# A change to a kernel

A Trainium2 kernel in Tile for eight cores. Each change is traced through the code before it is run; then its result is given, and at the end why.

## The inputs

From the reference program:

~~~python
D_MODEL = 1024
BATCH = 1
SEQ = 512
DEPTH = 2
LRU_WIDTH = D_MODEL
LRU_BLOCKS = 8
LRU_BLOCK = LRU_WIDTH // LRU_BLOCKS
CONV_WIDTH = 4
LRU_C = 8.0
FOX_HEADS = 16
FOX_HEAD_DIM = D_MODEL // FOX_HEADS
FOX_WIDTH = FOX_HEADS * FOX_HEAD_DIM
FOX_BLOCK = 128
MLSTM_HEADS = 8
MLSTM_HEAD_DIM = D_MODEL // MLSTM_HEADS
MLSTM_WIDTH = MLSTM_HEADS * MLSTM_HEAD_DIM
MLSTM_CHUNK = 64
N_BRANCHES = 3
PEER_HEADS = 8
PEER_TOPK = 16
N_KEYS = 128
N_EXPERTS = N_KEYS * N_KEYS
PEER_QDIM = 256
PEER_HALF = PEER_QDIM // 2
PEER_BLOCK = 64
NORM_EPS = 1e-6
IN_SIZES = (LRU_WIDTH, 3 * FOX_WIDTH, FOX_HEADS, 3 * MLSTM_WIDTH, 2 * MLSTM_HEADS, MLSTM_WIDTH, N_BRANCHES * D_MODEL)
IN_COLS = LRU_WIDTH + 3 * FOX_WIDTH + FOX_HEADS + 3 * MLSTM_WIDTH + 2 * MLSTM_HEADS + MLSTM_WIDTH + N_BRANCHES * D_MODEL
kernel_name = 'hybrid_rglru_fox_mlstm_peer'
~~~

The reference program's inputs, by name, type and shape, before any split over the cores:

~~~text
x: bfloat16 [1, 512, 1024]
norm1_w: bfloat16 [2, 1024]
w_in: bfloat16 [2, 1024, 11296]
lru_conv_w: bfloat16 [2, 4, 1024]
lru_conv_b: bfloat16 [2, 1024]
lru_wa: bfloat16 [2, 8, 128, 128]
lru_ba: bfloat16 [2, 1024]
lru_wx: bfloat16 [2, 8, 128, 128]
lru_bx: bfloat16 [2, 1024]
lru_lambda: bfloat16 [2, 1024]
fox_fgate_b: bfloat16 [2, 16]
mlstm_igate_b: bfloat16 [2, 8]
mlstm_fgate_b: bfloat16 [2, 8]
mlstm_norm_w: bfloat16 [2, 1024]
merge_gate_b: bfloat16 [2, 3072]
w_br_lru: bfloat16 [2, 1024, 1024]
w_br_fox: bfloat16 [2, 1024, 1024]
w_br_mlstm: bfloat16 [2, 1024, 1024]
w_out: bfloat16 [2, 1024, 1024]
norm2_w: bfloat16 [2, 1024]
peer_wq: bfloat16 [2, 1024, 2048]
peer_subkeys1: bfloat16 [2, 128, 128]
peer_subkeys2: bfloat16 [2, 128, 128]
peer_u: bfloat16 [2, 16384, 1024]
peer_v: bfloat16 [2, 16384, 1024]
final_norm_w: bfloat16 [1024]
~~~

## The kernel

This version passes the check below. Parts that the changes do not touch are left out, as marked.

~~~python
from contextlib import ExitStack
import concourse.bass as bass
from concourse import mybir
from concourse.kernels.custom_comms.mesh import tile_mesh_allgather_device, tile_mesh_alltoall_device
BF = mybir.dt.bfloat16
F16 = mybir.dt.float16
F32 = mybir.dt.float32
U32 = mybir.dt.uint32
ALU = mybir.AluOpType
AF = mybir.ActivationFunctionType
AX = mybir.AxisListType
G8 = [list(range(8))]
EPS = 1e-6
NEG = -3.0e38
C3 = ("core_a", "core_b", "hbm")
def input_shard_spec():
    return {
        "lru_conv_w": (None, None, C3),
        "lru_conv_b": (None, C3),
        "lru_wa": (None, C3, None, None),
        "lru_ba": (None, C3),
        "lru_wx": (None, C3, None, None),
# ... lines 23 to 31 left out
def kernel(tc, ins, outs):
    nc = tc.nc
    V, A, PE, GP, SP = nc.vector, nc.scalar, nc.tensor, nc.gpsimd, nc.sync
    pid = SP.partition_id()
    pidv = V.partition_id()
    NLE, EXPT, GELU = "natural_log_exp_and_others", "exp_and_others", "gelu_apprx_tanh_and_others"
    HF = [slice(0, 32), slice(32, 64)]
    with (
# ... lines 40 to 43 left out
        tc.tile_pool(name="dr", bufs=1, space=bass.MemoryType.DRAM) as dp,
        tc.manual_schedule(engines={mybir.EngineType.PE, mybir.EngineType.Activation, mybir.EngineType.SP}),
    ):
        def mm_ps(name, dt=F32):
            return pp.tile([128, 512 if dt == F32 else 1024], dt, name=name, tag="mm")
        def sm_ps(name, dt=F32):
            return pp.tile([128, 512 if dt == F32 else 1024], dt, name=name, tag="sm")
        BUFS = {"E1": 3, "P": 2, "PT": 2, "Et": 2}
        def tl(name, shape, dt, tag):
            return ap_.tile(list(shape), dt, name=name, tag=tag, bufs=BUFS.get(tag, 1))
        def big(name, shape=(128, 8, 1024), dt=BF):
            return wp.tile(list(shape), dt, name=name, tag="big", bufs=5)
        def after(dma, inst):
            tc.add_manual_dep(dma.ins, inst.ins.name,
                              mybir.DependencyInfo(mybir.DependencyClass.Sync, mybir.DependencyReason.SCHED_ONLY),
                              reason="order")
        def preload(s):
            A.preload_act_table_set(s)
# ... lines 62 to 70 left out
        rows = cp.tile([128, 128], BF, name="rows")
# ... lines 72 to 74 left out
        SEG = dict(lru=0, fq=1024, fk=2048, fv=3072, mq=4112, mk=5136, mv=6160, mo=7200,
                   g0=8224, g1=9248, g2=10272)
        WO = {s: i * 128 for i, s in enumerate(("lru", "fq", "fk", "mq", "mk", "mo", "g0", "g1", "g2", "fv", "mv", "g"))}
        def load_win(l):
            wt = wp.tile([128, 8 * 1568], BF, name=f"win{l}", tag="win")
# ... lines 80 to 85 left out
            wgl = cp.tile([128, 8, 32], BF, name=f"wgl{l}", tag="wgl")
            def ld(s, m):
                d = SP.dma_start(out=v[s], in_=wl[:, :, bass.ds(SEG[s] + pid * 128, 128)])
                if m is not None:
                    after(d, m)
            def first(m=None):
                for o, c in ((0, 4096), (16, 7184)):
                    d = SP.dma_start(out=wgl[:, :, o:o + 16], in_=wl[:, :, c:c + 16])
                    if m is not None:
                        after(d, m)
                ld("lru", m)
                ld("fq", m)
                for a, nme in enumerate(("lru_wa", "lru_wx")):
                    SP.dma_start(out=wax[:, a, :], in_=ins[nme][l, 0])
                if l:
                    for s in ("fk", "fv", "mv"):
                        ld(s, m)
            V.memset(v["g"], 0.0)
            def gate_cols():
                wg = v["g"]
                for c, off in ((0, bass.ds(2 * pidv, 1)), (32, bass.ds(1 + 2 * pidv, 1)),
                               (64, bass.ds(24 + pidv, 1)), (96, bass.ds(16 + pidv, 1))):
                    V.tensor_copy(wg[:, :, c:c + 3], wgl[:, :, off].broadcast_to([128, 8, 3]))
            def rest(m=None, j=0):
                for s in (("mq", "mk", "mo"), ("g0", "g1", "g2"))[j] if l else ("fk", "mq", "mk", "fv", "mv", "mo", "g0", "g1", "g2"):
                    ld(s, m)
# ... lines 112 to 124 left out
        gbb = cp.tile([128, 2], BF, name="gbb")
# ... lines 126 to 129 left out
        identh = cp.tile([128, 128], F16, name="identh")
        identb = cp.tile([128, 128], BF, name="identb")
# ... lines 132 to 135 left out
        onesb = cp.tile([128, 128], BF, name="onesb")
        V.memset(onesb[:], 1.0)
        maskb = cp.tile([128, 128], F16, name="maskb")
# ... lines 139 to 141 left out
        mask01 = cp.tile([128, 128], F16, name="mask01")
# ... lines 143 to 145 left out
        iota = cp.tile([128, 128], F16, name="iota")
# ... lines 147 to 152 left out
        self_ = cp.tile([128, 3, 128], BF, name="selrows")
# ... lines 154 to 158 left out
        selcol = cp.tile([128, 2], BF, name="selcol")
# ... lines 160 to 163 left out
        one11 = cp.tile([128, 1], F32, name="one11")
        V.memset(one11[:], 1.0)
        epsc = cp.tile([128, 1], F32, name="epsc")
        V.memset(epsc[:], EPS)
        oms = cp.tile([128, 128], BF, name="oms")
        V.memset(oms[:], 1.0 / 1024)
        identf = cp.tile([128, 128], F32, name="identf")
        V.tensor_copy(identf[:], identh[:])
        tiny = cp.tile([128, 1], F32, name="tiny")
        V.memset(tiny[:], 1e-37)
        mk = cp.tile([128, 4], F32, name="mk")
# ... lines 175 to 177 left out
        diag = cp.tile([128, 128], BF, name="diag")
        ones256 = onesb[:, 0:1].broadcast_to([128, 256])
        PTV = (0, 2, 3)
        def bass_pair(t, base):
            return [t[:, base:base + 128], t[:, base + 256:base + 384]]
        ssq = cp.tile([128, 12], F32, name="ssq")
        junk = tl("junk", [128, 2, 1024], BF, "D4")
        def stat(i):
            if i % 2 == 0:
                A.activation(junk[:, 0, :], x_sb[:, i, :], AF.Square, accum_out=ssq[:, i:i + 1])
            else:
                V.tensor_tensor_reduce(junk[:, 1, :], x_sb[:, i, :], x_sb[:, i, :], 1.0, 0.0, ALU.mult, ALU.add,
                                       ssq[:, i:i + 1])
        def scale(i):
            A.activation(ssq[:, 4 + i:5 + i], ssq[:, i:i + 1], AF.Ln, bias=epsc[:], scale=1.0 / 1024)
            A.activation(ssq[:, 8 + i:9 + i], ssq[:, 4 + i:5 + i], AF.Exp, scale=-0.5)
            V.tensor_scalar(xs[:, i, :], x_sb[:, i, :], ssq[:, 8 + i:9 + i], None, ALU.mult)
# ... lines 195 to 197 left out
        with tc.manual_schedule(engines={mybir.EngineType.DVE}):
# ... lines 199 to 207 left out
            cols = cp.tile([128, 128], F32, name="cols")
# ... lines 209 to 225 left out
            gb = cp.tile([128, 2], F32, name="gb")
            A.copy(gb[:], gbb[:])
            half = cp.tile([128, 16], F32, name="half")
# ... lines 229 to 235 left out
            lamt = cp.tile([128, 12], F32, name="lamt")
# ... lines 237 to 242 left out
            kk = cp.tile([128, 4], F32, name="kk")
            V.tensor_scalar(kk[:, 0:2], lamt[:, 8:10], 4.0, None, ALU.mult)
            V.tensor_scalar(kk[:, 2:4], lamt[:, 8:10], -4.0, None, ALU.mult)
            tsel = cp.tile([128, 16], F32, name="tsel")
            V.tensor_reduce(tsel[:], sel[:, :, :, 0], axis=AX.X, op=ALU.add)
            tselh = cp.tile([128, 16], F16, name="tselh")
            V.tensor_copy(tselh[:], tsel[:])
            hmask = cp.tile([128, 8], F32, name="hmask")
            V.tensor_reduce(hmask[:], sel[:, :, :, 0].rearrange("p t h -> p h t"), axis=AX.X, op=ALU.add)
        taps = cp.tile([128, 2, 4, 128], F16, name="taps")
# ... lines 253 to 255 left out
        xT = cp.tile([128, 8, 64], F32, name="xT")
        def own_x():
            xop = sm_ps("xop", BF)
            for k in range(8):
                PE.transpose(xop[:, k * 64:(k + 1) * 64], xo[:, k * 128:(k + 1) * 128], identb[0:64, 0:64])
            V.tensor_copy(xT[:].rearrange("p k t -> p (k t)"), xop[:, 0:512])
        class Rms:
            def __init__(self, wcol, out, sl=slice(0, 64)):
                self.wcol, self.out, self.sl, self.n = wcol, out, sl, sl.stop - sl.start
            def pre(self, ks=slice(0, 8)):
                n, sl = self.n, self.sl
                if ks.start == 0:
                    self.sq = tl("sq", [128, 8, 64], BF, "mhh")
                    self.xw = tl("xw", [128, 8, 64], F32, "mh")
                A.activation(self.sq[:, ks, 0:n], xT[:, ks, sl], AF.Square)
                V.tensor_tensor(self.xw[:, ks, 0:n], xT[:, ks, sl],
                                self.wcol[:, ks].unsqueeze(2).broadcast_to([128, ks.stop - ks.start, n]), ALU.mult)
            def mm(self):
                n = self.n
                ps = sm_ps("rms")
                for k in range(8):
                    PE.matmul(ps[:, 0:n], lhsT=oms[:], rhs=self.sq[:, k, 0:n], start=(k == 0), stop=(k == 7))
                rs = tl("rs", [128, 2, 64], F32, "rs")
                A.activation(rs[:, 0, 0:n], ps[:, 0:n], AF.Ln, bias=epsc[:])
                A.activation(rs[:, 1, 0:n], rs[:, 0, 0:n], AF.Exp, scale=-0.5)
                V.tensor_tensor(self.out, self.xw[:, :, 0:n], rs[:, 1:2, 0:n].broadcast_to([128, 8, n]), ALU.mult)
        UT = wp.tile([128, 16, 8, 128], BF, name="UT")
        def load_u(l, i):
            return SP.dma_start(out=UT[:, i].rearrange("p k e -> p (k e)"),
                                in_=ins["peer_u"][l][i * 128:(i + 1) * 128, :])
        class Ustream:
            def __init__(self, end, od):
                self.i, self.end, self.od = 0, end, od
            def go(self, n, eng=None):
                m = None
                for _ in range(n):
                    if self.i >= self.end:
                        return m
                    i = self.od[self.i]
                    utp = mm_ps("utp", BF)
                    for k in range(8):
                        m = PE.transpose(utp[:, k * 128:(k + 1) * 128], UT[:, i, k, :], identb[:])
                    on_v = i % 2 == 0 if eng is None else eng == "v"
                    (V.tensor_copy if on_v else A.copy)(UT[:, i].rearrange("p k e -> p (k e)"), utp[:])
                    self.i += 1
                return m
        def parts(t):
            return [t[:, o:o + 1536].rearrange("p (r s t) -> p r s t", r=8, s=3) for o in (0, 1536)]
        def a2a(o, i):
            tile_mesh_alltoall_device(tc, o.rearrange("p r s t -> p r (s t)"), i.rearrange("p r s t -> p r (s t)"),
                                      replica_groups=G8)
        class Mixer:
# ... lines 308 to 339 left out
            def proj(self, seg, h):
                ps = mm_ps("proj")
                for k in range(8):
                    m = PE.matmul(ps[:, 0:256], lhsT=self.w[seg][:, k, :], rhs=self.xnT[:, k, 256 * h:256 * h + 256],
                                  start=(k == 0), stop=(k == 7))
                self.last = m
                return ps[:, 0:256]
            def hs(self, h):
                return slice(256 * h, 256 * h + 256)
            def p_lru(self, h):
                A.copy(self.zp[:, 3 + 256 * h:259 + 256 * h], self.proj("lru", h))
            def p_g(self, h):
                A.activation(self.gz[:, self.hs(h)], self.proj("g", h), AF.Identity, bias=gb[:, self.l:self.l + 1])
            def p_fq(self, h):
                A.activation(self.fqT[:, self.hs(h)], self.proj("fq", h), AF.Copy, scale=0.125)
            def p_fk(self, h):
                V.tensor_copy(self.fkT[:, self.hs(h)], self.proj("fk", h))
            def p_mq(self, h):
                A.activation(self.mqT[:, self.hs(h)], self.proj("mq", h), AF.Copy, scale=128.0 ** -0.5)
            def p_mk(self, h):
                V.tensor_copy(self.mkT[:, self.hs(h)], self.proj("mk", h))
            def p_v(self, i):
                vps = mm_ps("vps")
                for k in range(8):
                    self.vm = PE.matmul(vps[:, 0:256], lhsT=self.xnT[:, k, i * 128:(i + 1) * 128], rhs=self.w["v"][:, k, :],
                              start=(k == 0), stop=(k == 7))
                V.tensor_copy(self.vx[:, i, 0:256], vps[:, 0:256])
            def slot(self, s, h):
                return (self.sA if s < 3 else self.sB)[:, :, s % 3, HF[h]]
            def tok(self, apx):
                return apx.rearrange("p (r j) -> p r j", r=8)
            def p_gate(self, b, h):
                A.activation(self.slot((1, 2, 5)[b], h), self.tok(self.proj(f"g{b}", h)), AF.Identity, bias=hgb(self.l, b), scale=0.5)
            def p_og(self, h):
                og = self.og[:, self.hs(h)]
                A.activation(og, self.proj("mo", h), AF.Tanh, scale=0.5)
                V.tensor_scalar(og, og, 1.0, hnw(self.l), ALU.add, ALU.mult)
            def g_chain(self, h):
                g, hs = self.grow, self.hs(h)
                gz = self.gz[:, hs]
                t = self.og[:, hs]
                A.activation(t, gz, AF.Abs)
                A.activation(t, t, AF.Exp, scale=-1.0)
                A.activation(t, t, AF.Ln, bias=one11[:])
                V.scalar_tensor_tensor(t, gz, 0.0, t, ALU.min, ALU.subtract)
                V.tensor_tensor_scan(g[:, 3, hs], ones256, t, 0.0 if h == 0 else g[:, 3, 255:256], ALU.mult, ALU.add)
            def g_fix(self, h):
                hs = self.hs(h)
                V.tensor_copy(self.grow[96:99, 3, hs], self.gz[96:99, hs])
                f, t = self.grow[:, 3, hs], self.og[:, hs]
                hm = self.lrx[:, hs].bitcast(BF)
                V.tensor_copy(hm[:, 0:256], f)
                V.scalar_tensor_tensor(t, hm[:, 0:256], mk[:, 2:3], f, ALU.mult, ALU.add)
                V.tensor_copy(hm[:, 256:512], t)
                V.scalar_tensor_tensor(self.cmb[:, hs], hm[:, 256:512], mk[:, 3:4], t, ALU.mult, ALU.add)
            def conv(self, h):
                cv = self.cv[h] = mm_ps("cv")
                for k in range(4):
                    PE.matmul(cv[:, 0:256], lhsT=taps[:, self.l, k, :], rhs=self.zp[:, k + 256 * h:k + 256 * h + 256],
                              start=(k == 0), stop=(k == 3))
            def lru_gates(self, h):
                hs = self.hs(h)
                A.activation(self.xch[:, hs], self.cv[h][:, 0:256], AF.Identity, bias=cvec(0, self.l))
                rp = self.rp[h] = mm_ps("rp")
                PE.matmul(rp[:, 0:256], lhsT=self.w["wa"], rhs=self.xch[:, hs], start=True, stop=True)
                PE.matmul(rp[:, 256:512], lhsT=self.w["wx"], rhs=self.xch[:, hs], start=True, stop=True)
            def lru_act(self, h):
                l, hs, lr, rp = self.l, self.hs(h), self.lr, self.rp[h]
                t3, l0, l1, l2 = self.lrx[:, hs], lr[:, 0, hs], lr[:, 1, hs], lr[:, 2, hs]
                A.activation(l0, rp[:, 0:256], AF.Tanh, bias=hba(l), scale=0.5)
                A.activation(l1, rp[:, 256:512], AF.Tanh, bias=hbx(l), scale=0.5)
                A.activation(l2, l0, AF.Exp, bias=kk[:, 2 + l:3 + l], scale=kk[:, 2 + l:3 + l])
                A.activation(l0, l0, AF.Tanh, bias=kk[:, l:l + 1], scale=kk[:, l:l + 1])
                V.tensor_tensor(t3, l2, l2, ALU.mult)
                V.scalar_tensor_tensor(t3, t3, 1.0, l0, ALU.add, ALU.mult)
                V.scalar_tensor_tensor(l1, l1, 1.0, self.xch[:, hs], ALU.add, ALU.mult)
            def lru_end(self, h):
                hs, lr, t3 = self.hs(h), self.lr, self.lrx[:, self.hs(h)]
                A.activation(t3, t3, AF.Ln, bias=tiny[:])
                A.activation(t3, t3, AF.Exp, scale=0.5)
                V.scalar_tensor_tensor(lr[:, 1, hs], lr[:, 1, hs], 0.5, t3, ALU.mult, ALU.mult)
                V.tensor_tensor_scan(lr[:, 0, hs], lr[:, 2, hs], lr[:, 1, hs], 0.0 if h == 0 else lr[:, 0, 255:256],
                                     ALU.mult, ALU.add)
            def lru_out(self, h):
                A.copy(self.slot(0, h), self.tok(self.lr[:, 0, self.hs(h)]))
            def m_eps(self, h):
                hs = self.hs(h)
                eps_ = sm_ps("eps_")
                PE.matmul(eps_[:, 0:256], lhsT=self_[:, 2, :], rhs=self.cmb[:, hs], start=True, stop=True)
                V.tensor_tensor_scan(self.Mb[:, hs], ones256, eps_[:, 0:256], 0.0 if h == 0 else self.Mb[:, 255:256],
                                     ALU.mult, ALU.max)
            def m_col(self, h):
                colp = sm_ps("colp")
                for jj in range(2):
                    j = 2 * h + jj
                    PE.matmul(colp[:, 4 * jj:4 * jj + 2], lhsT=self.cmb[:, j * 128:(j + 1) * 128], rhs=selcol[:],
                              start=True, stop=True)
                c = self.col[:, 2 * h:2 * h + 2, :]
                V.tensor_copy(c[:, :, 0:2], colp[:, 0:8].rearrange("p (j x) -> p j x", j=2)[:, :, 0:2])
                for jj in range(2):
                    V.tensor_tensor_reduce(diag[:], self.Mb[:, (2 * h + jj) * 128:(2 * h + jj + 1) * 128], identf[:], 1.0, 0.0,
                                           ALU.mult, ALU.add, c[:, jj, 2:3])
                V.tensor_tensor(c[:, :, 3], c[:, :, 1], c[:, :, 2], ALU.add)
                A.activation(c[:, :, 4], c[:, :, 3], AF.Exp, scale=-1.0)
            EB = {0: [(0, [(0, 0, 0), (1, 1, 256)], 384)],
                  1: [(384, [(0, 2, 0), (1, 2, 256)], 512), (896, [(2, 2, 0), (3, 3, 256)], 384)]}
            def epos(self, j, i):
                for base, blks, _ in self.EB[i // 2]:
                    for jj, q0, o in blks:
                        if jj == j:
                            return base + o + (i - q0) * 128
            def m_sp(self, h):
                for gi, (base, blks, n) in enumerate(self.EB[h]):
                    sp = self.sp[gi] = sm_ps("sp")
                    for j, q0, o in blks:
                        w = (2 * h + 2 - q0) * 128
                        PE.matmul(sp[:, o:o + w], lhsT=self.mkT[:, j * 128:(j + 1) * 128],
                                  rhs=self.mqT[:, q0 * 128:q0 * 128 + w], start=True, stop=True)
            def m_E(self, h):
                for gi, (base, blks, n) in enumerate(self.EB[h]):
                    Et = tl("Et", [128, 512], F32, "Et")
                    for j, q0, o in blks:
                        w = (2 * h + 2 - q0) * 128
                        A.activation(Et[:, o:o + w], self.Mb[:, q0 * 128:q0 * 128 + w], AF.Exp,
                                     bias=self.col[:, j, 0:1], scale=-1.0)
                    E = self.Em[:, base:base + n]
                    V.scalar_tensor_tensor(E, Et[:, 0:n], 1.0, self.sp[gi][:, 0:n], ALU.min, ALU.mult)
                    if h == 0 or gi == 1:
                        d = bass_pair(self.Em, base)
                        for x in d:
                            V.tensor_tensor(x, x, mask01[:], ALU.mult)
            def m_nps(self, h):
                if self.mh is None:
                    self.mh = tl("mh", [128, 4, 128], F32, "mh")
                mst, mh = self.mst, self.mh
                nps = sm_ps("nps")
                for ii in range(2):
                    i = 2 * h + ii
                    for j in range(i + 1):
                        e = self.epos(j, i)
                        PE.matmul(nps[:, 129 * ii:129 * ii + 129], lhsT=self.Em[:, e:e + 128], rhs=self.vx[:, j, 128:257],
                                  start=(j == 0), stop=(j == i))
                n3 = nps[:, 0:258].rearrange("p (i c) -> p i c", i=2)
                m2 = mst[:, 2 * h:2 * h + 2, :]
                V.scalar_tensor_tensor(m2[:, :, 1], n3[:, :, 128], -1.0, self.col[:, 2 * h:2 * h + 2, 4], ALU.mult, ALU.max)
                V.tensor_tensor(m2[:, :, 0], n3[:, :, 128], m2[:, :, 1], ALU.max)
                V.reciprocal(m2[:, :, 1], m2[:, :, 0])
                V.tensor_tensor(mh[:, 2 * h:2 * h + 2, :], n3[:, :, 0:128], m2[:, :, 1:2].broadcast_to([128, 2, 128]), ALU.mult)
                for i in (2 * h, 2 * h + 1):
                    V.bn_stats(mst[:, i, 2:8], mh[:, i, :])
                    V.bn_aggr(mst[:, i, 8:10], mst[:, i, 2:8])
            def m_ln(self, h):
                mst, mh, mr = self.mst, self.mh, self.mr
                A.activation(mr[:, 2 * h:2 * h + 2], mst[:, 2 * h:2 * h + 2, 9], AF.Ln, bias=epsc[:])
                A.activation(mr[:, 4 + 2 * h:6 + 2 * h], mr[:, 2 * h:2 * h + 2], AF.Exp, scale=-0.5)
                if self.mhh is None:
                    self.mhh = tl("mhh", [128, 4, 128], F16, "mhh")
                for i in (2 * h, 2 * h + 1):
                    V.tensor_scalar(self.mhh[:, i, :], mh[:, i, :], mst[:, i, 8:9], mr[:, 4 + i:5 + i],
                                    ALU.subtract, ALU.mult)
            def m_out(self, h):
                mtp = sm_ps("mtp", F16)
                for i in range(2):
                    PE.transpose(mtp[:, i * 128:(i + 1) * 128], self.mhh[:, 2 * h + i, :], identh[:])
                V.tensor_tensor(self.slot(4, h), self.tok(mtp[:, 0:256]), self.tok(self.og[:, self.hs(h)]), ALU.mult)
            def f_negc(self, h):
                hs = self.hs(h)
                ncp = sm_ps("ncp")
                for x in range(2):
                    PE.matmul(ncp[:, 256 * x:256 * x + 256], lhsT=self_[:, x, :], rhs=self.cmb[:, hs], start=True, stop=True)
                A.copy(self.negc[:, :, hs], ncp[:].rearrange("p (x t) -> p x t", x=2))
            def f_S(self, qt):
                n = (qt + 1) * 128
                fst = self.fst[:, qt]
                for x in range(2):
                    S = mm_ps("S")
                    hp = slice(64 * x, 64 * x + 64)
                    PE.matmul(S[:, 0:n], lhsT=self.fqT[hp, qt * 128:n], rhs=self.fkT[hp, 0:n], start=True, stop=False)
                    PE.matmul(S[:, n - 128:n], lhsT=identh[:], rhs=maskb[:], start=False, stop=True)
                    V.tensor_tensor_reduce(self.ss[:, x, 0:n], S[:, 0:n], self.negc[:, x, 0:n], 1.0, NEG, ALU.add, ALU.max,
                                           fst[:, 0, x:x + 1])
                V.tensor_scalar(fst[:, 1, :], fst[:, 0, :], -1.0, None, ALU.mult)
            def f_E(self, qt):
                n = (qt + 1) * 128
                fst = self.fst[:, qt]
                P = self.P[qt] = tl("P", [128, 2, 512], F16, "P")
                for x in range(2):
                    A.activation(P[:, x, 0:n], self.ss[:, x, 0:n], AF.Exp, bias=fst[:, 1, x:x + 1],
                                 accum_out=fst[:, 2, x:x + 1])
                V.reciprocal(fst[:, 0, :], fst[:, 2, :])
            def f_T(self, qt):
                n = (qt + 1) * 128
                ptp = sm_ps("ptp", F16)
                for x in range(2):
                    for j in range(qt + 1):
                        PE.transpose(ptp[:, x * n + j * 128:x * n + (j + 1) * 128], self.P[qt][:, x, j * 128:(j + 1) * 128],
                                     identh[:])
                PT = self.PT[qt] = tl("PT", [128, 1024], F16, "PT")
                (V.tensor_copy if qt in PTV else A.copy)(PT[:, 0:2 * n], ptp[:, 0:2 * n])
            def f_O(self, qt):
                n = (qt + 1) * 128
                op = sm_ps("op")
                for x in range(2):
                    for j in range(qt + 1):
                        PE.matmul(op[:, 64 * x:64 * x + 64], lhsT=self.PT[qt][:, x * n + j * 128:x * n + (j + 1) * 128],
                                  rhs=self.vx[:, j, 64 * x:64 * x + 64], start=(j == 0), stop=(j == qt))
                V.tensor_tensor(self.yb[:, qt, :].rearrange("p (x d) -> p x d", x=2),
                                op[:, 0:128].rearrange("p (x d) -> p x d", x=2),
                                self.fst[:, qt, 0, :].unsqueeze(2).broadcast_to([128, 2, 64]), ALU.mult)
            def f_Y(self, qt):
                ytp = sm_ps("ytp", F16)
                PE.transpose(ytp[:, 0:128], self.yb[:, qt, :], identh[:])
                r0 = 4 * (qt % 2)
                V.tensor_copy(self.sB[:, r0:r0 + 4, 0, HF[qt // 2]], ytp[:, 0:128].rearrange("p (r j) -> p r j", r=4))
            def send_first(self):
                l = self.l
                self.rA = tl(f"rcva{l}", [128, 8, 3, 64], F16, "rcva")[:]
                a2a(self.rA, self.sA)
                self.wq0 = wp.tile([128, 8, 1024], BF, name=f"wq0_{l}", tag="win")
            def whole(self, us):
                with tc.manual_schedule(engines={mybir.EngineType.DVE}):
                    seq(self, us, """lru0 g0 gch0 lru1 g1 fix0 gch1 fq0 fk0 ox mq0 mk0 conv0 eps0 v0 lrug0 negc0 conv1 fix1 v1
                        lrug1""")
                seq(self, us, """EXPT lact0 og0 S0 col0 sp0 E0 lact1 eps1 negc1 S1 mE0 fq1 T0 og1 E1 NLE lend0 fk1 mq1 nps0 O0 T1
                    lend1 mk1 Y0 col1 O1 ln0 v2 S2 sp1 Y1 v3 E2 mout0 lout0 S3 mE1 gate00 gate01 T2 E3 lout1
                    gate10 nps1 gate11 sendA T3 O2 O3 Y2 gate20 ldU Y3 ln1 gate21 mout1""")
            def part1(self, us, hook1, hook2):
                seq(self, us, "g0 lru0 fq0")
                hook1()
                seq(self, us, "gch0 fix0 conv0 fk0 v0")
                hook2()
                seq(self, us, "v1")
                self.dep = self.vm
                seq(self, us, """lrug0 mq0 mk0 gate00 eps0 negc0 EXPT lact0 og0 S0 col0 sp0 E0 S1 mE0 gate10 T0
                    E1 gate20 nps0""")
            def part2(self, us):
                seq(self, us, """g1 lru1 NLE gch1 fix1 O0 T1 fq1 conv1 fk1 lend0 Y0 mq1 O1 mk1 lrug1 v2 v3 eps1 negc1 ln0 Y1
                    EXPT lact1 og1 NLE lend1 mout0 lout0 S2 col1 sp1 uv uv E2 S3 lout1 mE1 gate01 T2 E3 gate11 ua nps1
                    sendA T3 ua O2 O3 Y2 gate21 Y3 ln1 ua ua mout1""")
        def seq(m, us, text):
            names = dict(g=m.p_g, lru=m.p_lru, fq=m.p_fq, fk=m.p_fk, mq=m.p_mq, mk=m.p_mk, v=m.p_v, og=m.p_og,
                         gch=m.g_chain, fix=m.g_fix, conv=m.conv, lrug=m.lru_gates, lact=m.lru_act, lend=m.lru_end,
                         lout=m.lru_out, eps=m.m_eps, col=m.m_col, sp=m.m_sp, mE=m.m_E, nps=m.m_nps, ln=m.m_ln,
                         mout=m.m_out, negc=m.f_negc, S=m.f_S, E=m.f_E, T=m.f_T, O=m.f_O, Y=m.f_Y)
            for t in text.split():
                if t in ("EXPT", "NLE"):
                    preload(EXPT if t == "EXPT" else NLE)
                elif t == "ox":
                    own_x()
                elif t == "sendA":
                    m.send_first()
                elif t == "u":
                    us.go(1)
                elif t in ("ua", "uv"):
                    us.go(1, t[1])
                elif t == "ldU":
                    us.end = 4
                    for i in range(2, 4):
                        after(load_u(0, i), m.last)
                elif t.startswith("gate"):
                    m.p_gate(int(t[4]), int(t[5]))
                else:
                    names[t[:-1]](int(t[-1]))
        class Vphase:
            def __init__(self, l, act, wrc, vt):
                self.l, self.act, self.wrc, self.vt = l, act, wrc, vt
            def coef(self, hh, groups=(0, 1, 2, 3)):
                for i4 in groups:
                    s4 = slice(4 * i4, 4 * i4 + 4)
                    wv_ = self.wrc[hh][:, :, s4, :].rearrange("p r i t -> p i r t")
                    V.tensor_tensor(wv_, self.act[:].rearrange("p i (r t) -> p i r t", r=8)[:, s4, :, HF[hh]],
                                    wv_, ALU.mult)
            def k(self, hh, k, t0=0, n=32):
                if k == 0:
                    self.n = n
                    self.ysn = tl("ysn", [128, 2048], F16, "D4")[:, 0:64 * n].rearrange("p (r k t) -> p r k t", r=8, k=8)
                vp = mm_ps("vp")
                for i in range(16):
                    m = PE.matmul(vp[:, 0:8 * n], lhsT=self.vt[i // 8][:, i % 8, k * 128:(k + 1) * 128],
                                  rhs=self.wrc[hh][:, :, i, t0:t0 + n], start=(i == 0), stop=(i == 15))
                (V.tensor_copy if k % 2 == 0 else A.copy)(
                    self.ysn[:, :, k, :], vp[:, 0:8 * n].rearrange("p (r t) -> p r t", r=8))
                return m
            def send(self):
                n = self.n
                self.yrc = tl("yrc", [128, 2048], F16, "C4")[:, 0:64 * n].rearrange("p (r k t) -> p r k t", r=8, k=8)
                tile_mesh_alltoall_device(tc, self.yrc.rearrange("p r k t -> p r (k t)"),
                                          self.ysn.rearrange("p r k t -> p r (k t)"), replica_groups=G8)
            def red(self, hh):
                yp = sm_ps("yp")
                for r in range(8):
                    PE.matmul(yp[:, 0:256], lhsT=identh[:], rhs=self.yrc[:, r].rearrange("p k t -> p (k t)"),
                              start=(r == 0), stop=(r == 7))
                V.tensor_tensor(xT[:, :, HF[hh]], xT[:, :, HF[hh]],
                                yp[:, 0:256].rearrange("p (k t) -> p k t", k=8), ALU.add)
        def final_part(q, yrc, j0, n, last):
            rs = slice(j0, j0 + n)
            y = [sm_ps("yp")[:, 0:4 * n] for _ in range(2)]
            for h in range(2):
                if last:
                    PE.matmul(y[h], lhsT=identf[:], rhs=xT[:, 4 * h:4 * h + 4, rs], start=True, stop=False)
            if last:
                wps = mm_ps("warm")
                for _ in range(26):
                    PE.matmul(wps[:, 0:128], lhsT=identh[:], rhs=identh[:], start=True, stop=True)
            for h in range(2):
                for r in range(8):
                    PE.matmul(y[h], lhsT=identh[:], rhs=yrc[:, r, 4 * h:4 * h + 4].rearrange("p k t -> p (k t)"),
                              start=(r == 0 and not last), stop=(r == 7))
            yield
            sq = tl("sq", [128, 8, 64], BF, "mhh")
            xw = tl("xw", [128, 8, 64], F16, "mh")
            for h in range(2):
                y3 = y[h].rearrange("p (k t) -> p k t", k=4)
                ks = slice(4 * h, 4 * h + 4)
                if not last:
                    V.tensor_tensor(xT[:, ks, rs], xT[:, ks, rs], y3, ALU.add)
                    y3 = xT[:, ks, rs]
                A.activation(sq[:, ks, 0:n], y3, AF.Square)
                V.tensor_tensor(xw[:, ks, 0:n], y3, nf[:, ks].unsqueeze(2).broadcast_to([128, 4, n]), ALU.mult)
            yield
            ps = sm_ps("rms")
            for k in range(8):
                PE.matmul(ps[0:n, 0:1], lhsT=sq[:, k, 0:n], rhs=oms[:, 0:1], start=(k == 0), stop=(k == 7))
            fp = [(sm_ps, mm_ps)[h]("fp", F16) for h in range(2)]
            for k in range(8):
                PE.transpose(fp[k // 4][0:n, (k % 4) * 128:(k % 4 + 1) * 128], xw[:, k, 0:n], identh[:])
            rc = tl("rs", [128, 2, 64], F32, "rs")
            A.activation(rc[0:n, 0, 0:1], ps[0:n, 0:1], AF.Ln, bias=epsc[0:n])
            A.activation(rc[0:n, 1, 0:1], rc[0:n, 0, 0:1], AF.Exp, scale=-0.5)
            ob = tl("ob", [32, 1024], BF, "Et")
            V.tensor_scalar(ob[0:n, 0:512], fp[0][0:n, 0:512], rc[0:n, 1, 0:1], None, ALU.mult)
            A.activation(ob[0:n, 512:1024], fp[1][0:n, 0:512], AF.Copy, scale=rc[0:n, 1, 0:1])
            og_ = big(f"og{q}", (n, 8, 1024))
            tile_mesh_allgather_device(tc, og_[:], ob[0:n, :], "R p f -> S p R f", replica_groups=G8)
            t0 = 256 * (j0 // 32)
            SP.dma_start(out=outs[0][0, t0:t0 + 256, :].rearrange("(r t) d -> t r d", r=8)[j0 % 32:j0 % 32 + n],
                         in_=og_[:])
            yield
        def load_wq(l, hf, t, q):
            return SP.dma_start(out=t[:, 2 * q:2 * q + 2, :],
                                in_=ins["peer_wq"][l].rearrange("(k p) c -> p k c", p=128)[
                                    :, 2 * q:2 * q + 2, hf * 1024:(hf + 1) * 1024])
        def load_merge(l, dep):
            wbr = []
            for nme in ("w_br_lru", "w_br_fox", "w_br_mlstm", "w_out"):
                t = big(f"{nme}_{l}")
                for q in range(4):
                    d = SP.dma_start(out=t[:, 2 * q:2 * q + 2, :],
                                     in_=ins[nme][l].rearrange("(k p) c -> p k c", p=128)[:, 2 * q:2 * q + 2, :])
                    if dep is not None:
                        after(d, dep)
                wbr.append(t)
            return wbr[:3], wbr[3]
        def load_sub(l):
            t = tl("subn", [128, 2, 128], BF, "subn")
            SP.dma_start(out=t[:, 0, :], in_=ins["peer_subkeys1"][l])
            SP.dma_start(out=t[:, 1, :], in_=ins["peer_subkeys2"][l])
            return t
        mix = Mixer(0, w_cur, xnT)
        us_next = Ustream(2, list(range(16)))
        for l in range(2):
            w = w_cur
            us = us_next
            if l == 0:
                wbr, wo = load_merge(0, None)
                subn = load_sub(0)
                for i in range(2):
                    load_u(0, i)
                mix.whole(us)
            else:
                subn = load_sub(1)
                for i in (12, 13, 14, 15, 0, 1, 2, 3, 4, 5, 6, 7):
                    after(load_u(1, i), mix.dep)
                wbr, wo = load_merge(1, mix.dep)
                mix.part2(us)
            rcvt = tl(f"rcvt{l}", [128, 4096], F16, "xnT")
            mix.rB = rcvt[:, 0:1536].rearrange("p (r s t) -> p r s t", r=8, s=3)
            a2a(mix.rB, mix.sB)
            rcvb = big(f"rcv{l}", (128, 4096), F32)
            subT = tl("subT", [128, 2, 128], BF, "subT")
            sbp = sm_ps("sbp", BF)
            for j in range(2):
                PE.transpose(sbp[:, j * 128:(j + 1) * 128], subn[:, j, :], identb[:])
            V.tensor_copy(subT[:].rearrange("p j n -> p (j n)"), sbp[:, 0:256])
            wq = [mix.wq0, big(f"wq1_{l}")]
            us.go(1, "v")
            preload(EXPT)
            A.activation(mix.rA[:, :, 1:3, :], mix.rA[:, :, 1:3, :], AF.Tanh)
            A.activation(mix.rB[:, :, 2, :], mix.rB[:, :, 2, :], AF.Tanh)
            preload(NLE)
            mT = tl("mT", [128, 8, 64], F16, "mT")
            macc = rcvb[:, 0:1536].rearrange("p (b j t) -> p b j t", b=3, j=8)
            for b in range(3):
                if b == 1:
                    us.go(2, "v")
                mps = [mm_ps("mp")]
                mps.append(mm_ps("mp") if b == 2 else mps[0])
                for j in range(8):
                    for k in range(8):
                        mp = mps[j // 4]
                        m = PE.matmul(mp[:, j * 64:(j + 1) * 64], lhsT=wbr[b][:, k, j * 128:(j + 1) * 128],
                                      rhs=mix.rA[:, k, 0, :] if b == 0 else mix.rB[:, k, b - 1, :], start=(k == 0), stop=(k == 7))
                        if b == 0 and (j, k) == ((7, 7) if l == 0 else (5, 0)):
                            for hf, q in ((0, 0), (0, 1), (0, 2), (0, 3), (1, 0), (1, 1), (1, 2), (1, 3)):
                                after(load_wq(l, hf, wq[hf], q), m)
                        if k == 7 and j % 4 == 3 and b == 2:
                            js = slice(j - 3, j + 1)
                            V.scalar_tensor_tensor(macc[:, b, js], mix.rB[:, js, 2, :], 1.0,
                                                   mp[:, (j - 3) * 64:(j + 1) * 64].rearrange("p (j t) -> p j t", j=4),
                                                   ALU.add, ALU.mult)
                            V.tensor_tensor(mT[:, js], macc[:, 0, js], macc[:, 2, js], ALU.add)
                if b < 2:
                    V.scalar_tensor_tensor(macc[:, b], mix.rA[:, :, 1 + b, :], 1.0, mp[:].rearrange("p (j t) -> p j t", j=8),
                                           ALU.add, ALU.mult)
                if b == 1:
                    V.tensor_tensor(macc[:, 0], macc[:, 0], macc[:, 1], ALU.add)
            us.go(1 if l == 0 else 2)
            hown = tl("hown", [128, 8, 64], F16, "hown")
            r2 = Rms(n2(l), hown[:])
            xps = [mm_ps("xp"), mm_ps("xp")]
            for jh in range(2):
                xp = xps[jh]
                ks = slice(4 * jh, 4 * jh + 4)
                for j in range(4):
                    for k in range(8):
                        PE.matmul(xp[:, j * 64:(j + 1) * 64], lhsT=wo[:, k, (4 * jh + j) * 128:(4 * jh + j + 1) * 128],
                                  rhs=mT[:, k, :], start=(k == 0), stop=(k == 7))
                xk = xT[:, ks].rearrange("p k t -> p (k t)")
                V.scalar_tensor_tensor(xk, xp[:, 0:256], 0.5, xk, ALU.mult, ALU.add)
                r2.pre(ks)
            us.go(1)
            r2.mm()
            us.go(16)
            hnT = tl(f"hnT{l}", [128, 8, 512], F16, "xnT")
            tile_mesh_allgather_device(tc, hnT[:].rearrange("p k (r t) -> p k r t", r=8), hown[:],
                                       "R p k t -> S p k R t", replica_groups=G8)
            qT = tl("qT", [128, 2, 4, 16, 8], F16, "zp")
            qps = [sm_ps("qp"), sm_ps("qp")]
            for hw in range(2):
                for hf in range(2):
                    for h in range(4 * hw, 4 * hw + 4):
                        c = (h % 4) * 256 + hf * 128
                        for k in range(8):
                            m_q = PE.matmul(qps[hf][:, h * 64:(h + 1) * 64], lhsT=wq[hw][:, k, c:c + 128],
                                      rhs=hown[:, k, :], start=(k == 0), stop=(k == 7))
            vsrc = ins["peer_v"][l].rearrange("(i p) d -> p i d", p=128)
            act = big(f"act{l}", (128, 16, 512), F16)
            wrb = big(f"wr{l}", (128, 2, 8, 16, 32), F16)
            vt = [big(f"v{j}_{l}") for j in range(2)]
            wsnb = big(f"wsn{l}", (128, 2, 8, 16, 8, 4), F16)
            def load_v(j, m):
                for q in range(4):
                    after(SP.dma_start(out=vt[j][:, 2 * q:2 * q + 2, :],
                                       in_=vsrc[:, 8 * j + 2 * q:8 * j + 2 * q + 2, :]), m)
            if l == 0:
                for ii in range(4, 12):
                    after(load_u(0, ii), m_q)
            sps = [sm_ps("s1p"), sm_ps("s2p")]
            for hf in range(2):
                (V.tensor_copy if hf == 0 else A.copy)(
                    qT[:, hf], qps[hf][:].rearrange("p (h t T) -> p T t h", h=8, T=4))
            for hf in range(2):
                for T in range(4):
                    PE.matmul(sps[hf][:, T * 128:(T + 1) * 128], lhsT=qT[:, hf, T].rearrange("p t h -> p (t h)"),
                              rhs=subT[:, hf, :], start=True, stop=True)
            v1 = tl("v1", [128, 4, 16], F32, "v1")
            v2 = tl("v2", [128, 4, 16], F32, "v2")
            i1 = tl("i1", [128, 4, 16], U32, "i1")
            sT = [[sps[j][:, T * 128:(T + 1) * 128] for T in range(4)] for j in range(2)]
            for T in range(4):
                V.max(v2[:, T, 0:8], sT[1][T])
            sc = tl("sc", [128, 4, 128], F32, "Et")
            V.tensor_tensor(sc[:], sps[1][:].rearrange("p (T n) -> p T n", T=4),
                            v2[:, :, 0:1].broadcast_to([128, 4, 128]), ALU.subtract)
            for T in range(4):
                s1, s2 = sT[0][T], sT[1][T]
                tr1 = tl("tr1", [128, 128], F32, "mkT")
                tr2 = tl("tr2", [128, 128], F32, "fqT")
                V.max(v1[:, T, 0:8], s1)
                V.match_replace(tr1[:], v1[:, T, 0:8], s1, NEG)
                V.max(v1[:, T, 8:16], tr1[:])
                V.max_index(i1[:, T, 0:8], v1[:, T, 0:8], s1)
                V.max_index(i1[:, T, 8:16], v1[:, T, 8:16], tr1[:])
                V.match_replace(tr2[:], v2[:, T, 0:8], s2, NEG)
                V.max(v2[:, T, 8:16], tr2[:])
            cand = tl("cand", [128, 4, 100], F32, "vx")
            V.tensor_tensor(cand[:, :, 0:64].rearrange("p T (a b) -> p T a b", a=4),
                            v1[:, :, 0:4].unsqueeze(3).broadcast_to([128, 4, 4, 16]),
                            v2[:].unsqueeze(2).broadcast_to([128, 4, 4, 16]), ALU.add)
            V.tensor_tensor(cand[:, :, 64:100].rearrange("p T (a b) -> p T a b", a=12),
                            v1[:, :, 4:16].unsqueeze(3).broadcast_to([128, 4, 12, 3]),
                            v2[:, :, 0:3].unsqueeze(2).broadcast_to([128, 4, 12, 3]), ALU.add)
            ct = tl("ct", [128, 4, 16], F32, "ct")
            for T in range(4):
                cr = tl("cr", [128, 100], F32, "mqT")
                V.max(ct[:, T, 0:8], cand[:, T, :])
                V.match_replace(cr[:], ct[:, T, 0:8], cand[:, T, :], NEG)
                V.max(ct[:, T, 8:16], cr[:])
            b16 = lambda a: a.broadcast_to([128, 4, 16])
            sm = tl("sm", [128, 8, 4, 16], F32, "mh")
            z = tl("z", [128, 8, 4], F32, "z")
            V.tensor_tensor(sm[:, 0], ct[:], b16(ct[:, :, 0:1]), ALU.subtract)
            V.tensor_tensor(sm[:, 2], v1[:], b16(v1[:, :, 0:1]), ALU.subtract)
            V.scalar_tensor_tensor(z[:, 2, :], v1[:, :, 0], -1.0, v1[:, :, 0], ALU.mult, ALU.max)
            V.scalar_tensor_tensor(z[:, 3, :], v2[:, :, 0], -1.0, v2[:, :, 0], ALU.mult, ALU.max)
            V.tensor_tensor(z[:, 2, :], z[:, 2, :], z[:, 3, :], ALU.add)
            V.tensor_tensor(z[:, 2, :], z[:, 2, :], sm[:, 0, :, 15], ALU.subtract)
            V.tensor_tensor(z[:, 4, :], ct[:, :, 15], v2[:, :, 0], ALU.subtract)
            V.scalar_tensor_tensor(z[:, 5, :], z[:, 2, :], -(2.0 ** -19), z[:, 4, :], ALU.mult, ALU.add)
            V.tensor_tensor(sm[:, 5], b16(z[:, 5, :].unsqueeze(2)), v1[:], ALU.subtract)
            V.tensor_scalar(sm[:, 5], sm[:, 5], 1.0, None, ALU.min)
            scf = sc[:].rearrange("p T n -> p (T n)")
            A.activation(scf, scf, AF.Exp)
            erd = dp.tile([128, 512], F32, name=f"erd{l}")
            SP.dma_start(out=erd[:], in_=scf)
            erdv = erd[:].rearrange("(t h) n -> h t n", h=8)
            o8 = us.od[0]
            erb = [wrb[:].rearrange("p a r i t -> p (a r i t)").bitcast(F32).rearrange("p (s n) -> p s n", n=512),
                   UT[:, o8:o8 + 8].rearrange("p s k e -> p s (k e)").bitcast(F32)]
            def er_load(j):
                for x in range(16):
                    SP.dma_start(out=erb[j][8 * x:8 * x + 8], in_=erdv[:, 8 * j:8 * j + 8])
            er_load(0)
            up_, un = [None], [0]
            def u_run(n):
                for _ in range(n):
                    q, k = un[0] // 8, un[0] % 8
                    un[0] += 1
                    i = us.od[q]
                    if k == 0:
                        if us.i <= q + 1:
                            us.end = 16
                            us.go(q + 2 - us.i, 'a' if q < 8 else None)
                        up_[0] = mm_ps("up")
                    up = up_[0]
                    m = PE.matmul(up[:], lhsT=UT[:, i, k, :], rhs=hnT[:, k, :], start=(k == 0), stop=(k == 7))
                    if k == 7:
                        if q == 0:
                            if l == 0:
                                for ii in range(12, 16):
                                    after(load_u(0, ii), m)
                            load_v(0, m)
                        A.activation(act[:, i, :], up[:], AF.Gelu_apprx_tanh)
                return m
            preload(GELU)
            u_run(40)
            if us.i < 7:
                us.end = 16
                us.go(1, "a")
            preload(NLE)
            A.activation(sm[:, 6], sm[:, 5], AF.Exp)
            A.activation(sm[:, 1], sm[:, 0], AF.Exp)
            A.activation(sm[:, 3], sm[:, 2], AF.Exp)
            preload(GELU)
            V.tensor_reduce(z[:, 0, :], sm[:, 1], axis=AX.X, op=ALU.add)
            V.reciprocal(z[:, 1, :], z[:, 0, :])
            V.tensor_tensor(sm[:, 4], sm[:, 3], b16(z[:, 1, :].unsqueeze(2)), ALU.mult)
            V.tensor_copy(sm[:, 7], i1[:])
            zz = tl("zz", [128, 4096], mybir.dt.uint8, "C4")
            zq = zz[:, 0:2048].bitcast(F32).rearrange("p (T n) -> p T n", T=4)
            zh = zz[:, 2048:4096].bitcast(F16).rearrange("p (j T n) -> p j T n", j=2, T=4)
            hm = hmask[:].unsqueeze(1).unsqueeze(2).broadcast_to([128, 4, 16, 8])
            for o, j in ((zq, 6), (zh[:, 0], 4), (zh[:, 1], 7)):
                V.tensor_tensor(o.rearrange("p T (k h) -> p T k h", h=8),
                                sm[:, j].unsqueeze(3).broadcast_to([128, 4, 16, 8]), hm, ALU.mult)
            u_run(18)
            rows3 = sm_ps("rows3")
            for T in range(4):
                PE.matmul(rows3[:, T * 16:T * 16 + 16], lhsT=zq[:, T, :], rhs=tsel[:], start=True, stop=True)
                for j in range(2):
                    PE.matmul(rows3[:, 64 + j * 64 + T * 16:64 + j * 64 + T * 16 + 16], lhsT=zh[:, j, T, :],
                              rhs=tselh[:], start=True, stop=True)
            rw = tl("rw", [128, 3, 4, 16], F32, "rw")
            V.tensor_copy(rw[:].rearrange("p j T t -> p (j T t)"), rows3[:, 0:192])
            m_u = u_run(6)
            er_load(1)
            pair = [None]
            def p_mm(t):
                if t % 2 == 0:
                    pair[0] = tl("Pm", [128, 2, 4, 128], F16, "P"), tl("Am", [128, 2, 4, 128], F16, "PT")
                Pm, Am = pair[0][0][:, t % 2], pair[0][1][:, t % 2]
                er = erb[t // 8][:, t % 8]
                for T in range(4):
                    e = er[:, T * 128:(T + 1) * 128]
                    V.scalar_tensor_tensor(Pm[:, T, :], e, rw[:, 0, T, t:t + 1], e, ALU.is_ge, ALU.mult)
                    (V if T < 2 else GP).tensor_scalar(Am[:, T, :], iota[:], rw[:, 2, T, t:t + 1], rw[:, 1, T, t:t + 1],
                                                       ALU.is_equal, ALU.mult)
                return Pm, Am
            wrc = [wrb[:, 0], wrb[:, 1]]
            wsn = [wsnb[:, 0], wsnb[:, 1]]
            def w_mm(t, pa):
                hh, tt = t // 8, t % 8
                wps = mm_ps("wps")
                for T in range(4):
                    m = PE.matmul(wps[:, T * 128:(T + 1) * 128], lhsT=pa[0][:, T, :], rhs=pa[1][:, T, :], start=True, stop=True)
                A.copy(wsn[hh][:, :, :, tt, :].rearrange("p c i T -> p (c i) T"),
                       wps[:].rearrange("p (T ci) -> p ci T", T=4))
                if tt == 7:
                    tile_mesh_alltoall_device(tc, wrc[hh].rearrange("p r i t -> p r (i t)"),
                                              wsn[hh].rearrange("p c i t T -> p c (i t T)"), replica_groups=G8)
                return m
            vph = Vphase(l, act, wrc, vt)
            vk = 0
            load_v(1, m_u)
            if l == 0:
                w_cur, win_first, win_gate, win_rest = load_win(1)
            with tc.manual_schedule(engines={mybir.EngineType.DVE}):
                pa = p_mm(0)
                for t in range(16):
                    nxt = p_mm(t + 1) if t < 15 and t != 11 else None
                    if t < 12:
                        m = u_run(6 if t % 3 == 0 else 5)
                        if l == 0 and t == 9:
                            win_first(m)
                        if l == 0 and t == 11:
                            win_rest(m)
                    else:
                        vph.k(0, vk)
                        vk += 1
                    if t == 11:
                        vph.coef(0, [us.od[4 * g] // 4 for g in range(4)])
                        nxt = p_mm(12)
                    m_w = w_mm(t, pa)
                    pa = nxt
                if l == 0:
                    for i in range(8, 12):
                        after(load_u(1, i), m_w)
                while vk < 8:
                    m = vph.k(0, vk)
                    vk += 1
                vph.send()
                yA = vph.yrc
                vph.coef(1)
                nb = 32 if l == 0 else 16
                for k in range(3 if l == 0 else 4):
                    m = vph.k(1, k, 0, nb)
# ... lines 977 to 1013 left out
                def ag(h):
                    tile_mesh_allgather_device(
                        tc, xnT[:, :, 256 * h:256 * h + 256].rearrange("p k (r t) -> p k r t", r=8), xown[:, :, HF[h]],
                        "R p k t -> S p k R t", replica_groups=G8)
# ... lines 1018 to 1023 left out
                def redb():
                    vph.red(1)
                    rr[1].pre()
                def rmsb():
                    rr[1].mm()
                    ag(1)
                mix.part1(us_next, redb, rmsb)
~~~

## The check

Each version is built for the chip and then run in the instruction-level simulator with its race detector on. The run must end, and the outputs must be finite and agree with the reference within bounds. A version can fail by a data race, a semaphore race, a deadlock, NaN or inf, wrong values, a read of memory that it has not written, or a refusal by the build. The simulator fills memory that was never written with NaN and refuses most reads of bytes that still belong to an earlier tile. Tile gives a tile its slot at its first write; tiles of one tag take their slots in the order in which the code first writes them, while other ready work may be reordered; a deadlock over slots is found when the kernel is built.

## Change 1, to the kernel above

~~~diff
--- before.py
+++ after.py
@@ -593,8 +593,8 @@
                 elif t in ("ua", "uv"):
                     us.go(1, t[1])
                 elif t == "ldU":
-                    us.end = 4
-                    for i in range(2, 4):
+                    us.end = 5
+                    for i in range(2, 5):
                         after(load_u(0, i), m.last)
                 elif t.startswith("gate"):
                     m.p_gate(int(t[4]), int(t[5]))
@@ -793,7 +793,7 @@
                     after(SP.dma_start(out=vt[j][:, 2 * q:2 * q + 2, :],
                                        in_=vsrc[:, 8 * j + 2 * q:8 * j + 2 * q + 2, :]), m)
             if l == 0:
-                for ii in range(4, 12):
+                for ii in range(5, 12):
                     after(load_u(0, ii), m_q)
             sps = [sm_ps("s1p"), sm_ps("s2p")]
             for hf in range(2):
~~~

### Trace

1. Hunks.
- `ldU`: `us.end` goes 4 → 5 and the loop `range(2, 4)` → `range(2, 5)`. One more SP DMA writes `UT[:, 4]`, ordered after `m.last`. The stream `us` may now transpose block 4 before `u_run`, which touches one more `utp` of tag "mm".
- Layer 0 load after `m_q`: `range(4, 12)` → `range(5, 12)`. The load of `UT[:, 4]` is dropped here.

2. Is each block loaded exactly once in layer 0? `for i in range(2): load_u(0, i)` gives 0 and 1. `ldU` gives 2, 3, 4. The `m_q` loop gives 5 to 11. `for ii in range(12, 16)` gives 12 to 15. All sixteen are covered with no repeat, so no block is transposed twice or reloaded over its transposed form.

3. Who calls `go`, and with what index? `Ustream(2, list(range(16)))` starts at i=0, end=2. The text of `whole` has no `u`, `ua` or `uv` token, so i stays 0 until `ldU` sets end=5.
- `us.go(1, "v")`: block 0.
- at `b == 1`, `us.go(2, "v")`: blocks 1, 2.
- `us.go(1 if l == 0 else 2)`: block 3, i=4.
- `us.go(1)` before `r2.mm()`: formerly 4 >= 4 returned; now block 4 is done, i=5.
- `us.go(16)`: 5 >= 5 returns at once.

Each of these blocks has its load traced earlier in the code.

4. Does `u_run` still keep ahead with i=5?
- q=0..2: `us.i <= q + 1` is 5 <= 1, 2, 3, false.
- q=3: 5 <= 4 is false. Formerly 4 <= 4 held and block 4 was done here by ACT ('a').
- q=4: 5 <= 5 holds, `us.end = 16`, `us.go(1, 'a')` does block 5, i=6.

After `u_run(40)`, `us.i < 7` is 6 < 7, so block 6 is done, i=7. Formerly i was also 6 at this point, so from q=4 on the sequence is the same. At q=15, `q + 2 - us.i` is bounded by end=16 as before. The matmul on `UT[:, 4, k, :]` at q=4 comes after its transpose and copy.

5. Is the new transpose legal, and are its accesses ordered? Eight `PE.transpose` calls fill `utp[:, 0:1024]` in BF, 2048 bytes, exactly one bank, each 128 columns of unit step. `on_v = i % 2 == 0 if eng is None` is true for i=4, so `V.tensor_copy` reads PSUM and writes bf16 into SBUF, which VectorE may do. The copy overwrites `UT[:, 4]` only after all transposes read it; these are accesses to one tile, so they carry tracked dependencies, as do DMA → transpose and copy → matmul.

6. Can the extra "mm" tile deadlock? PE order is now: `utp`(3), `xp`, `xp`, `utp`(4), then `r2.mm`, the query matmuls, `up`. The two `xp` tiles are released by `V.scalar_tensor_tensor(xk, xp[:, 0:256], ...)`, which needs only matmuls already issued and `xT`. `utp`(4) is released by the V copy, which needs only its own transposes. Neither waits on a PE instruction behind the new block. `r2.mm` needs `self.sq` from ACT, whose inputs are those V results. With any count of "mm" slots that already holds the two `xp` tiles, each holder of a slot drains; the pool's own line is left out, yet no new simultaneous holder is required.

7. Can the SP queue block? The added DMA waits on `m.last`, which at `ldU` is the last matmul of `gate20`, just before it in the text. The loads of 2 and 3 wait on the same instruction, so the third adds no later wait on PE. PE reaches `gate20` without needing block 4.

8. Does anything else use `UT[:, 4]` between `ldU` and its matmul? The printed aliasing is `erb[1]`, a view of `UT[:, o8:o8 + 8]` with o8=0, written by `er_load(1)`. That comes after `u_run(40)`, `u_run(18)` and `u_run(6)`, 64 steps, so q=0..7 are finished in code order and the write waits for those reads. `er_load(0)` goes to `wrb`. `Mixer.__init__` is left out; the remaining printed tokens, `Y3 ln1 gate21 mout1`, name no `UT`.

9. Does layer 1 see the change? `whole` runs only for l == 0, and the second hunk sits under `if l == 0`. Layer 1's loads and `part2` are untouched. The values of the transposed block are the same whichever engine copies it.

10. Weighing: the riskiest new access is the early transpose of `UT[:, 4]` at `us.go(1)`; it is closed by `for i in range(2, 5): after(load_u(0, i), m.last)`, which writes that block earlier in the code. Index counts rejoin the former ones at q=4. The forecast is a pass, with some doubt left for slots and unseen lines.

Verdict before the run: it passes the check (chance of passing: 93 in 100).

### Result

The version passed the check.

## Why change 1 passed

A near version produced NaN or inf:

~~~text
concourse.bass_interp.WorkerFailure: Worker process crashed during simulation: 1 (exit code 1), 2 (exit code 1), 3 (exit code 1), 4 (exit code 1), 5 (exit code 1), 6 (exit code 1), 7 (exit code 1), 8 (exit code 1)
Worker 1 raised bass_rust.NonfiniteError: utp_1320 has 131072 nan elements, 100%
(The other workers' errors are in this exception's `raised`, and on stderr.)
~~~

From that version to this one:

~~~diff
--- before.py
+++ after.py
@@ -595,5 +595,5 @@
                 elif t == "ldU":
                     us.end = 5
-                    for i in range(2, 4):
+                    for i in range(2, 5):
                         after(load_u(0, i), m.last)
                 elif t.startswith("gate"):
~~~

The place most likely to break is block 4 of `UT` in layer 0. `us.end = 5` lets the `us.go(1)` before `r2.mm()` transpose it, where the stream formerly stopped at 4. Its bytes must therefore be written by a load that stands earlier in the code. That load is the third trip of `for i in range(2, 5)` under `ldU`. The later loads of layer 0's `peer_u` start at 5 and 12, so no other load brings layer 0's block 4 into `UT[:, 4]`, and each of its blocks is loaded once.

The near version differs only in `range(2, 4)`. Block 4 was then never loaded, and the transposes read bytes that the simulator fills with NaN. The message fits: `utp_1320` has 131072 NaN elements, which is 128 × 1024, the whole tile of one block. It names no block index; that this is block 4 follows from the code, where in the near version it is the only block without a load, and from the pass once that one load was added.

The rule comes from the checker (memory never written holds NaN) and from the code. With the load in place, Tile's tracked dependencies order DMA, transpose and copy, and from q=4 `u_run` proceeds as before.

On a chip. No chip run of this version is shown, and a pass in the simulator leaves that open.

The trace in hindsight. The forecast was right. Steps 2 and 3 decided it: the load ranges cover 0 to 15 once, and the second `us.go(1)` takes block 4 after its load. Recounted: 2 + 3 + 7 + 4 = 16 loads; `us.i` runs 1, 3, 4, 5; `u_run` makes 40 + 18 + 6 = 64 steps, so q=0..7 end before `er_load(1)`.

Step 6 rested on a left-out line for the number of "mm" slots, and step 8 on the unseen `Mixer.__init__`; the build settles the first doubt and the simulator pass the second, for this version. The near version's run confirms what step 10 named as the closing line.

To carry over. When a stream's limit is raised by one block, check that the load range which feeds it is raised too, and that the later load range drops exactly that block, so each block is written once before its first read.
